# A change to a kernel

A Trainium2 kernel in raw Bass. Each change is traced through the code before it is run; then its result is given, and at the end why.

## The inputs

From the reference program:

~~~python
D_MODEL = 1024
BATCH = 1
SEQ = 512
DEPTH = 1
DEC_BATCH = 8
DEC_SEQ = 4
PAST_LEN = 1024
PAGE_SIZE = 128
D_CONV = D_MODEL // 2
CONV_W = 31
N_HEADS = 16
HEAD_DIM = D_MODEL // N_HEADS
N_KV_HEADS = 4
KV_GROUP = N_HEADS // N_KV_HEADS
IDX_HEADS = 8
IDX_DIM = 64
TOPK_MAX = 256
Q_BLOCK = 128
ROPE_THETA = 500000.0
ROPE_FRAC = 4
PEER_HEADS = 8
PEER_NKEYS = 128
PEER_N_EXPERTS = PEER_NKEYS * PEER_NKEYS
PEER_DQ = 128
PEER_TOPK = 16
PEER_BLOCK = 128
ALPHA = (2.0 * DEPTH) ** 0.25
BETA = (8.0 * DEPTH) ** -0.25
LN_EPS = 1e-5
kernel_name = 'gated_conformer_dsa_peer_decoder_step'
_gather_rows = jax.vmap(lambda a, i: jnp.take(a, i, axis=0))
_drawn_inputs = setup_inputs
def setup_inputs(seed: int = 0) -> dict:
    key = jax.random.key(seed)
    ks = jax.random.split(key, 24)
    n_pages = PAST_LEN // PAGE_SIZE
    n_used = DEC_BATCH * n_pages
    n_pool = n_used + max(1, n_used // 4)
    nrm = lambda k, shape: jax.random.normal(k, shape, dtype=jnp.float32)
    sizes, _ = _proj_layout()
    col_scale = jnp.concatenate([jnp.full((s,), sc, dtype=jnp.float32) for s, sc in
                                 zip(sizes, (1.0, 1.0, 1.0, BETA, 1.0, 1.0, 1.0, 1.0, 1.0))])
    page_table = jax.random.permutation(ks[0], n_pool)[:n_used].reshape(DEC_BATCH, n_pages).astype(jnp.int32)
    return {
        'x_prompt': nrm(ks[1], (BATCH, SEQ, D_MODEL)),
        'x_sample': nrm(ks[2], (DEC_BATCH, DEC_SEQ, D_MODEL)),
        'cache_k': nrm(ks[3], (n_pool, PAGE_SIZE, N_KV_HEADS, HEAD_DIM)),
        'cache_v': nrm(ks[4], (n_pool, PAGE_SIZE, N_KV_HEADS, HEAD_DIM)) * BETA,
        'cache_kidx': nrm(ks[5], (n_pool, PAGE_SIZE, IDX_DIM)),
        'state_conv': nrm(ks[6], (DEC_BATCH, CONV_W - 1, D_CONV)) * 0.5,
        'page_table': page_table,
        'w_in': nrm(ks[7], (D_MODEL, sum(sizes))) * D_MODEL ** -0.5 * col_scale,
        'conv_w': nrm(ks[8], (CONV_W, D_CONV)) * CONV_W ** -0.5,
        'conv_b': nrm(ks[9], (D_CONV,)) * 0.01,
        'conv_ln_g': 1.0 + 0.05 * nrm(ks[10], (D_CONV,)),
        'conv_ln_b': 0.01 * nrm(ks[11], (D_CONV,)),
        'w_conv_out': nrm(ks[12], (D_CONV, D_MODEL)) * D_CONV ** -0.5 * BETA,
        'w_out': nrm(ks[13], (D_MODEL, D_MODEL)) * D_MODEL ** -0.5 * BETA,
        'ln1_g': 1.0 + 0.05 * nrm(ks[14], (D_MODEL,)),
        'ln1_b': 0.01 * nrm(ks[15], (D_MODEL,)),
        'peer_w_query': nrm(ks[16], (D_MODEL, PEER_HEADS, PEER_DQ)) * D_MODEL ** -0.5,
        'peer_keys1': nrm(ks[17], (PEER_HEADS, PEER_NKEYS, PEER_DQ // 2)) * (PEER_DQ // 2) ** -0.5,
        'peer_keys2': nrm(ks[18], (PEER_HEADS, PEER_NKEYS, PEER_DQ // 2)) * (PEER_DQ // 2) ** -0.5,
        'peer_u': nrm(ks[19], (PEER_N_EXPERTS, D_MODEL)) * D_MODEL ** -0.5,
        'peer_v': nrm(ks[20], (PEER_N_EXPERTS, D_MODEL)) * BETA,
        'ln2_g': 1.0 + 0.05 * nrm(ks[21], (D_MODEL,)),
        'ln2_b': 0.01 * nrm(ks[22], (D_MODEL,)),
    }
def setup_inputs(seed=0):
    import zlib
    import numpy as np
    out = dict(_drawn_inputs(seed))
    spreads = {}
    factors = {'conv_b': 4.539, 'conv_ln_b': 6.29, 'ln2_b': 5.67}
    for name, (base, spread) in spreads.items():
        noise = np.random.default_rng([zlib.crc32(name.encode()), seed]).standard_normal(out[name].shape)
        drawn = base * np.exp(spread * noise) if base else spread * noise
        out[name] = __import__('jax').numpy.asarray(drawn.astype(out[name].dtype))
    for name, factor in factors.items():
        out[name] = (out[name] * factor).astype(out[name].dtype)
    return out
~~~

## The kernel

This version passes the check below. Parts that the changes do not touch are left out, as marked.

~~~python
from contextlib import ExitStack
import numpy as np
import concourse.bass as bass
from concourse import mybir
F32 = mybir.dt.float32
U32 = mybir.dt.uint32
I32 = mybir.dt.int32
ALU = mybir.AluOpType
ACT = mybir.ActivationFunctionType
AX = mybir.AxisListType
P = 128
D_MODEL = 1024
SEQ = 512
N_TILES = SEQ // P
DEC_BATCH, DEC_SEQ = 8, 4
N_SAMPLE = DEC_BATCH * DEC_SEQ
N_TOKENS = SEQ + N_SAMPLE
PAST_LEN, PAGE = 1024, 128
N_PAGES = PAST_LEN // PAGE
N_POOL = 80
D_CONV, CONV_W = 512, 31
N_HEADS, HEAD_DIM, N_KV = 16, 64, 4
KV_GROUP = N_HEADS // N_KV
D_KV = N_KV * HEAD_DIM
IDX_HEADS, IDX_DIM = 8, 64
ROPE_THETA, ROPE_DIM = 500000.0, 16
TOPK_PROMPT = min(256, SEQ // 4)
L_SAMPLE = PAST_LEN + DEC_SEQ
TOPK_SAMPLE = min(256, L_SAMPLE // 4)
PEER_HEADS, PEER_NKEYS, PEER_DQ, PEER_TOPK = 8, 128, 128, 16
SLOTS = PEER_HEADS * PEER_TOPK
ALPHA = 2.0 ** 0.25
LN_EPS = 1e-5
ATT_SCALE = HEAD_DIM ** -0.5
IDX_SCALE = (IDX_HEADS * IDX_DIM) ** -0.5
KC = D_MODEL // P
CC = D_CONV // P
MASKED = -1.0e30
TAKEN = -3.0e38
TAKEN_LIMIT = -2.0e38
Z_A, Z_B = 0, D_CONV
Z_Q = Z_B + D_CONV
Z_K = Z_Q + N_HEADS * HEAD_DIM
Z_QI = Z_K + D_KV
Z_KI = Z_QI + IDX_HEADS * IDX_DIM
Z_V = Z_KI + IDX_DIM
Z_WI = Z_V + D_KV
Z_GC = Z_WI + IDX_HEADS
Z_GA = Z_GC + D_MODEL
Z_COLS = Z_GA + D_MODEL
N_ROT = (Z_V - Z_Q) // HEAD_DIM
HEAD_AT = [(2 * (i // 8) + i % 2) * KV_GROUP + i // 2 % KV_GROUP for i in range(N_HEADS)]
BLK = 512
N_BLK = Z_COLS // BLK
BLK_REST = Z_COLS - N_BLK * BLK
RING = 4
CONV_PARAMS = CONV_W + 3
QB = 2 * DEC_SEQ
def build(nc, io):
    with ExitStack() as ctx:
        _build(nc, io, ctx)
def _build(nc, io, ctx):
    class Chain:
        def __init__(self, eng, semaphore):
            self.eng, self.sem, self.n = eng, semaphore, 0
        def restart(self):
            self.until(self.n)
            self.eng.sem_clear(self.sem)
            self.n = 0
        def mark(self, ins):
            ins.then_inc(self.sem, 1)
            self.n += 1
            return self.n
        def until(self, n):
            self.eng.wait_ge(self.sem, n)
        def link(self, ins):
            self.until(self.mark(ins))
    def sb(name, cols, parts=P, dt=F32):
        return ctx.enter_context(nc.sbuf_tensor(name, [parts, cols], dt))
    w_conv_out = sb("w_conv_out_s", CC * D_MODEL)
    w_out = sb("w_out_s", KC * D_MODEL)
    w_query = sb("w_query_s", KC * D_MODEL)
    peer_keys = sb("peer_keys_s", PEER_HEADS * PEER_NKEYS)
    ident = sb("ident_s", P)
    conv_p = sb("conv_p", CC * CONV_PARAMS)
# ... lines 86 to 103 left out
    U_COLS = CC * (P + CONV_W - 1)
# ... lines 105 to 110 left out
    late = sb("late", 2 * D_MODEL + RING * P + 6 * SLOTS)
# ... lines 112 to 122 left out
    bank = [ctx.enter_context(nc.psum_tensor(f"bank{i}", [P, BLK], F32)) for i in range(4)]
    acc = ctx.enter_context(nc.psum_tensor("acc", [P, D_MODEL], F32))
    wide = ctx.enter_context(nc.psum_tensor("wide", [P, D_MODEL], F32))
    s_bank = bank[0:2]
    t_bank = bank[2:4]
    zs = nc.dram_tensor("z_rows", (N_TILES + 1, P, Z_COLS), F32, kind="Internal").ap()
    att_s = nc.dram_tensor("att_sample", (DEC_BATCH, P, HEAD_DIM), F32, kind="Internal").ap()
    e_s = nc.dram_tensor("e_sample", (N_SAMPLE, SLOTS), U32, kind="Internal").ap()
    g_s = nc.dram_tensor("g_sample", (N_SAMPLE, SLOTS), F32, kind="Internal").ap()
    h_s = nc.dram_tensor("h_sample", (N_SAMPLE, D_MODEL), F32, kind="Internal").ap()
# ... lines 133 to 191 left out
    def sem(name):
        return ctx.enter_context(nc.semaphore(name))
    xT_in = sem("xT_in")
    xT_b_in = sem("xT_b_in")
    xT_c_in = sem("xT_c_in")
    w_in = [sem("w_in0"), sem("w_in1")]
    w_in_b = [sem("w_in_b0"), sem("w_in_b1")]
    w_in_c = [sem("w_in_c0"), sem("w_in_c1")]
    consts_in = sem("consts_in")
    projected = sem("projected")
    z_copied = sem("z_copied")
    z_stored = [sem(f"z_stored{k}") for k in range(2)]
    projected_b = sem("projected_b")
    z_copied_b = sem("z_copied_b")
    z_stored_b = sem("z_stored_b")
    projected_c = sem("projected_c")
    z_copied_c = sem("z_copied_c")
    z_stored_c = sem("z_stored_c")
    half_used = sem("half_used")
# ... lines 211 to 257 left out
    hu_read = sem("hu_read")
# ... lines 259 to 297 left out
    K_COLS = L_SAMPLE
# ... lines 299 to 326 left out
    def wait_apart(eng, semaphore, value):
        eng.wait_ge(semaphore, value)
        eng.sem_inc(passed, 1)
    S_T = N_TILES
    block = ctx.enter_context(nc.Block())
    GROUPS = 9
    LAG = 6
    N_STEPS = SLOTS + LAG
    N_GROUPS_B = 2 * (N_BLK + 1)
    STEP_B, STEP_C = 1.0 / N_GROUPS_B, 0.9 / N_GROUPS_B
    half_at = {int((k - 1) * STEP_C * N_STEPS) + 2: k for k in range(2, 2 * N_BLK + 2)}
    Q_SLOTS = SLOTS // 4
    AT_IDX, AT_TOPK, AT_ATT, AT_TAIL, AT_PEER = 0.05, 0.09, 0.20, 0.48, 0.71
    HEAD_STEP = (AT_TAIL - AT_ATT) / N_HEADS
    AT_S_SUM, AT_S_TOPK, AT_S_ATT, AT_S_TAIL = 0.04, 0.28, 0.66, 1.36
    S_IDX_STEP = (AT_S_TOPK - AT_S_SUM) / DEC_BATCH
    S_ATT_STEP = (AT_S_TAIL - AT_S_ATT) / DEC_BATCH
    def tail_at(x, n):
        return x if n == P else AT_S_TAIL + (x - AT_TAIL) * (2.0 - AT_S_TAIL) / (1.0 - AT_TAIL)
    class Strand:
        def __init__(self, pieces):
            self.pieces = pieces
            self.at = next(pieces, None)
        def step(self):
            self.at = next(self.pieces, None)
    def weave(front, slots, upto=None):
        while slots.at is not None or (front.at is not None and (upto is None or front.at < upto)):
            if slots.at is None or (front.at is not None and front.at < slots.at and (upto is None or front.at < upto)):
                front.step()
            else:
                slots.step()
    def nothing():
        return Strand(iter(()))
    @block.sync
    def _(sp):
        sp.dma_start(xT_a, io["xT_a"]).then_inc(xT_in, 16)
        for r in range(2):
            sp.dma_start(w_ring[:, r], io["w_in"][r]).then_inc(w_in[r], 16)
        with sp.Fori(1, N_BLK // 2) as i:
            for r in range(2):
                sp.wait_ge(projected, i * 2 + (r - 1))
                sp.dma_start(w_ring[:, r], io["w_in"][i * 2 + r]).then_inc(w_in[r], 16)
        sp.wait_ge(projected, N_BLK - 1)
        sp.dma_start(w_ring[:, 0, :, 0:BLK_REST], io["w_in_rest"]).then_inc(w_in[0], 16)
        sp.dma_start(xT_b, io["xT_b"]).then_inc(xT_b_in, 16)
        for k in range(2):
            sp.wait_ge(z_stored[k], 16 * (N_BLK // 2 + 1) + 16 * (k < 1))
        def tile_loads(t, n):
            sp.wait_ge(routed, t + 1)
            sp.dma_start(zt[0:n, :], zs[t, 0:n, :]).then_inc(z_loaded, 16)
            sp.dma_start(rope[0:n, :], io["rope"][t, 0:n, :]).then_inc(z_loaded, 16)
        def norm_loads(t, n, x_rows):
            sp.wait_ge(hu_ready, t + 1)
            sp.dma_start(h_t[0:n, :], x_rows).then_inc(x_in, 16)
            sp.dma_start(ln_gb[0:n], io["ln1"].partition_broadcast(n)).then_inc(x_in, 16)
        def front(t):
            tile_loads(t, P)
            sp.dma_start(causal[:, :], io["causal"][t]).then_inc(z_loaded, 16)
            sp.wait_ge(u_ready, t + 1)
            sp.dma_start(io["conv_prompt"], zt[P - (CONV_W - 1):P, Z_A:Z_A + D_CONV]).then_inc(rows_out, 16)
            sp.wait_ge(roped, t + 1)
            sp.dma_start(io["k_prompt"][t], zt[:, Z_K:Z_K + D_KV]).then_inc(rows_out, 16)
            sp.dma_start(io["v_prompt"][t], zt[:, Z_V:Z_V + D_KV]).then_inc(rows_out, 16)
            sp.dma_start(io["kidx_prompt"][t], zt[:, Z_KI:Z_KI + IDX_DIM]).then_inc(rows_out, 16)
            sp.wait_ge(pv_mm, t * N_HEADS + N_HEADS)
            norm_loads(t, P, io["x_rows"][t])
        def finish(t, n, total, out):
            sp.wait_ge(summed, total)
            sp.dma_start(v_ring[0:n, 0:2, :], io["ln2"].partition_broadcast(n)).then_inc(ln2_in, 16)
            sp.wait_ge(y_ready, t + 1)
            sp.dma_start(out, v_ring[0:n, 2, :]).then_inc(y_stored, 16)
        def front_sample():
# ... lines 399 to 422 left out
            def page(b, j):
                at = b * N_PAGES + j
                return sp.value_load(page_s[0:1, at:at + 1], min_val=0, max_val=N_POOL - 1)
# ... lines 426 to 454 left out
            for b in range(DEC_BATCH):
                rows = att_s[b].rearrange("(h q) d -> q h d", q=QB)[0:DEC_SEQ]
                dst = zt[b * DEC_SEQ:(b + 1) * DEC_SEQ, Z_Q:Z_Q + D_MODEL].rearrange("q (h d) -> q h d", h=N_HEADS)
                sp.dma_start(dst, rows).then_inc(scratch_in, 16)
            norm_loads(S_T, n, io["x_rows"][S_T, 0:n, :])
        front(0)
        sp.wait_ge(projected_b, N_GROUPS_B)
        for j in range(2):
            sp.dma_start(xT_c[j], io[f"xT_c{j}"]).then_inc(xT_c_in, 16)
        sp.wait_ge(z_stored_b, 16 * N_GROUPS_B)
        front(1)
        sp.wait_ge(z_stored_c, 16 * N_GROUPS_B)
        with sp.Fori(1, N_TILES - 1) as t:
            front(t + 1)
# ... lines 469 to 488 left out
        sp.wait_ge(y_stored, 16 * (N_TILES + 2))
        sp.wait_ge(rows_out, 64 * N_TILES + 80)
    @block.gpsimd
    def _(pool):
        for dst in (uT, kT, kiT, vrows):
            nc.gpsimd.memset(dst, 0.0).then_inc(s_zero, 1)
        nc.gpsimd.memset(zero, 0.0).then_inc(s_zero, 1)
        for s_ in (eu_ready, gu_ready):
            pool.sem_inc(s_, 1)
        pool.wait_ge(w_in[1], 16)
        for dst, src in ((ident, "ident"), (conv_p, "conv_params"), (w_conv_out, "w_conv_out"), (w_out, "w_out"),
                         (w_query, "w_query"), (peer_keys, "peer_keys")):
            pool.dma_start(dst[:, :], io[src]).then_inc(consts_in, 16)
        pool.dma_start(iota16, io["iota16"]).then_inc(consts_in, 16)
        pool.dma_start(quarter, io["quarter"]).then_inc(consts_in, 16)
        pool.wait_ge(s_zero, 5)
        def keep_values(t):
            pool.wait_ge(z_loaded, 48 * t + 48)
            nc.gpsimd.tensor_copy(v3[:, t, :], zt[:, Z_V:Z_V + D_KV]).then_inc(v_kept, 1)
        def hand_over(u, v):
            if v is not None:
                pool.wait_ge(dotted, v * SLOTS + SLOTS + RING)
                wait_apart(pool, summed, v * SLOTS + RING)
                nc.gpsimd.tensor_copy(e_v, e_u).then_inc(ev_ready, 1)
                wait_apart(pool, ev_ready, v + 1)
            if u is not None:
                wait_apart(pool, routed, u + 2)
                nc.gpsimd.tensor_copy(e_u, eidx[:, :]).then_inc(eu_ready, 1)
                if v is not None:
                    wait_apart(pool, weighted, v + 1)
                nc.gpsimd.tensor_copy(g_u, gate[:, :]).then_inc(gu_ready, 1)
                wait_apart(pool, eu_ready, u + 2)
        def fetch(ring, place, table, numbers, s, done):
            offs = bass.IndirectOffsetOnAxis(ap=numbers[:, s:s + 1], axis=0)
            nc.gpsimd.indirect_dma_start(ring[:, place, :], None, table, offs).then_inc(done[place], 16)
        def fetch_u(u, s):
            wait_apart(pool, dotted, u * SLOTS + s + 1)
            fetch(u_ring, s % RING, io["peer_u"], e_u, s, u_in)
        def fetch_v(v, s):
            if s == 0:
                pool.wait_ge(y_stored, v * 16 + 16)
            wait_apart(pool, summed, v * SLOTS + s + 1)
            fetch(v_ring, s % RING, io["peer_v"], e_v, s, v_in)
        def fetches(u, v, n):
            for s in range(n + LAG):
                if u is not None and s < n:
                    fetch_u(u, s)
                if v is not None and s >= LAG:
                    fetch_v(v, s - LAG)
        keep_values(0)
        pool.wait_ge(projected, N_BLK + 1)
        for i in range(N_BLK + 1):
            if i >= 2:
                pool.wait_ge(projected_b, 2 * (i - 1))
            dst, src = (w_ring[:, i % 2], io["w_in"][i]) if i < N_BLK else (w_ring[:, i % 2, :, 0:BLK_REST],
                                                                            io["w_in_rest"])
            pool.dma_start(dst, src).then_inc(w_in_b[i % 2], 16)
        pool.wait_ge(projected_b, N_GROUPS_B)
        def fetch_half(k):
            i, half = k // 2, k % 2
            if i >= 1:
                if half == 0:
                    pool.wait_ge(half_used, i)
                else:
                    pool.wait_ge(projected_c, 2 * i)
            rows = slice(KC // 2 * half, KC // 2 * (half + 1))
            if i < N_BLK:
                pool.dma_start(w_halves[:, half], io["w_in"][i][:, rows, :]).then_inc(w_in_c[half], 16)
            else:
                pool.dma_start(w_halves[:, half, :, 0:BLK_REST], io["w_in_rest"][:, rows, :]).then_inc(w_in_c[half], 16)
        fetch_half(0)
        fetch_half(1)
        hand_over(0, None)
        for s in range(SLOTS):
            if s in half_at:
                fetch_half(half_at[s])
            fetch_u(0, s)
            if s == 6:
                keep_values(1)
        with pool.Fori(1, N_TILES - 1) as t:
            hand_over(t, t - 1)
            for s in range(N_STEPS):
                if s < SLOTS:
                    fetch_u(t, s)
# ... lines 573 to 599 left out
    def _(act):
# ... lines 601 to 606 left out
        def store_block(i, r, width):
            act.wait_ge(projected, i * 2 + (r + 1))
            act.wait_ge(z_stored[r], i * 16 + 16)
            nc.scalar.copy(z_stage[:, r, 0:width], bank[r][:, 0:width]).then_inc(z_copied, 1)
            act.wait_ge(z_copied, i * 2 + (r + 3))
            act.dma_start(zs[0, :, bass.ds(i * (2 * BLK) + r * BLK, width)],
                          z_stage[:, r, 0:width]).then_inc(z_stored[r], 16)
# ... lines 614 to 616 left out
        store_block(N_BLK // 2, 0, BLK_REST)
        def store_blocks(first, at, ready, copied, stored):
            for g in range(N_GROUPS_B):
                yield at(g)
                i, t = g // 2, first + g % 2
                n = P if t < S_T else N_SAMPLE
                width = BLK if i < N_BLK else BLK_REST
                act.wait_ge(ready, g + 1)
                if g:
                    act.wait_ge(stored, 16 * g)
                nc.scalar.copy(z_stage_b[0:n, 0:width], acc[0:n, g % 2 * BLK:g % 2 * BLK + width]).then_inc(copied, 1)
                act.wait_ge(copied, g + 1)
                act.dma_start(zs[t, 0:n, i * BLK:i * BLK + width], z_stage_b[0:n, 0:width]).then_inc(stored, 16)
        def gates(t, n):
            act.wait_ge(z_loaded, 48 * t + 48)
            nc.scalar.activation(zt[0:n, Z_B:Z_B + D_CONV], zt[0:n, Z_B:Z_B + D_CONV], ACT.Sigmoid).then_inc(sig_b, 1)
            nc.scalar.activation(zt[0:n, Z_GC:], zt[0:n, Z_GC:], ACT.Sigmoid).then_inc(gates_ready, 1)
        def copy_group(g, dst, src):
            act.wait_ge(transposed, g + 1)
            nc.scalar.copy(dst, src).then_inc(t_copied, 1)
        def deviation(number, n):
            act.wait_ge(var_ready, number + 1)
            nc.scalar.activation(rstd[0:n, :], mean_var[0:n, 1:2], ACT.Sqrt).then_inc(std_ready, 1)
        def tail(t, n):
# ... lines 641 to 661 left out
            for r in range(2):
                yield tail_at(0.675 + 0.023 * r, n)
                act.wait_ge(pq_mm, 2 * t + r + 1)
                nc.scalar.copy(qhT[:, 4 * r:4 * r + 4, 0:n], quarters(s_bank[r])).then_inc(pq_copied, 1)
            act.wait_ge(rows_out, 64 * t + 64 if n == P else 64 * t + 80)
            for j in range(4):
                yield tail_at(0.705, n)
# ... lines 669 to 675 left out
            nc.scalar.activation(gate[0:n, :], logits[0:n, :], ACT.Exp).then_inc(exp_ready, 1)
        def front(t):
            yield 0.0
            gates(t, P)
            here = bass.ds(t * P, P)
            t_view = [b[:, :].rearrange("p (c n) -> p c n", c=4) for b in t_bank]
            yield 0.025
            copy_group(t * GROUPS, kT3[:, :, here], t_view[0][0:HEAD_DIM])
            copy_group(t * GROUPS + 1, kiT[0:IDX_DIM, here], t_bank[1][0:IDX_DIM, 0:P])
            for g in range(2):
                yield 0.03
                copy_group(t * GROUPS + 2 + g, qiT3[:, 4 * g:4 * g + 4, :], t_view[g % 2][0:IDX_DIM])
            for g in range(4):
                yield 0.035 + 0.002 * g
                copy_group(t * GROUPS + 4 + g, qT3[:, 4 * g:4 * g + 4, :], t_view[g % 2][0:HEAD_DIM])
            chain.link(nc.scalar.copy(uT3[:, :, 0:CONV_W - 1], uT3[:, :, P:P + CONV_W - 1]))
            chain.restart()
            copy_group(t * GROUPS + 8, uT3[:, :, CONV_W - 1:], t_view[0])
            for h in range(IDX_HEADS):
                yield AT_IDX + 0.005 * h + 0.001
                act.wait_ge(idx_mm, t * IDX_HEADS + h + 1)
                if h >= 2:
                    act.wait_ge(idx_used, t * IDX_HEADS + h - 1)
                nc.scalar.activation(sc2[:, h % 2, :], s_bank[h % 2][:, :], ACT.Relu).then_inc(idx_relu, 1)
            def exp(h):
                act.wait_ge(maxed, t * N_HEADS + h + 1)
                nc.scalar.activation(sc2[:, h % 2, :], sc2[:, h % 2, :], ACT.Exp, bias=neg_max[:, h:h + 1],
                                     scale=ATT_SCALE, accum_out=row_sum[:, HEAD_AT[h]:HEAD_AT[h] + 1]).then_inc(exped, 1)
            yield AT_ATT
            exp(0)
            for h in range(N_HEADS):
                if h + 1 < N_HEADS:
                    yield AT_ATT + (h + 1) * HEAD_STEP
                    exp(h + 1)
                yield AT_ATT + (h + 1.05) * HEAD_STEP
                act.wait_ge(p_trans, t * N_HEADS + h + 1)
                if h >= 2:
                    act.wait_ge(pv_mm, t * N_HEADS + h - 1)
                nc.scalar.copy(pt2[:, h % 2, :], t_bank[h % 2][:, :]).then_inc(p_copied, 1)
            yield from tail(t, P)
        def front_sample():
# ... lines 717 to 755 left out
            for b in range(DEC_BATCH):
# ... lines 757 to 773 left out
                for j, (src, lo, hi) in enumerate(((t_bank[1], 0, 4), (wide[:, 0:BLK], 4, 8))):
                    yield at + (0.6 + 0.05 * j) * S_ATT_STEP
                    act.wait_ge(s_pt, b * 3 + j + 1)
                    nc.scalar.copy(smp_pt[:, lo:hi, :], src[:, :].rearrange("p (t n) -> p t n", t=4)).then_inc(s_ptc, 1)
                act.wait_ge(s_pt, b * 3 + 3)
                nc.scalar.copy(smp_pt[0:DEC_SEQ, 8, :], wide[0:DEC_SEQ, BLK:BLK + P]).then_inc(s_ptc, 1)
            yield from tail(S_T, n)
        def hand_over(u, v, n=SLOTS, total=None):
            if v is not None:
                act.wait_ge(dotted, v * SLOTS + SLOTS + RING if total is None else total)
                nc.scalar.activation(gelu_a[:, 0:n], dots[:, 0:n], ACT.Gelu).then_inc(gelued, 1)
            if u is not None:
                act.wait_ge(routed, u + 2)
                if v is not None:
                    act.wait_ge(hu_read, v + 1)
                nc.scalar.copy(h_u, h_t).then_inc(hu_ready, 1)
            if v is not None:
                act.wait_ge(weighted, v + 1)
        def diagonals(v, n, lag, m, weights_id):
            for s in range(n):
                yield (s + lag - 1) / N_STEPS
                act.wait_ge(summed, v * SLOTS + s + 1)
                nc.scalar.activation(dg[:, s % RING, 0:m], weights_id, ACT.Copy,
                                     scale=w_v[:, s:s + 1]).then_inc(diag_ready, 1)
        def finish(v, n):
            act.wait_ge(var2_ready, v + 1)
            nc.scalar.activation(f_rstd[0:n, :], f_mean_var[0:n, 1:2], ACT.Sqrt).then_inc(std2_ready, 1)
        act.wait_ge(consts_in, 128)
        act.wait_ge(s_zero, 5)
        weave(Strand(front(0)), Strand(store_blocks(1, lambda g: (g + 1.4) * STEP_B, projected_b, z_copied_b, z_stored_b)))
        hand_over(0, None)
        act.wait_ge(z_stored_b, 16 * N_GROUPS_B)
        weave(Strand(front(1)), Strand(store_blocks(3, lambda g: (g + 1.6 - 0.5 * (g % 2)) * STEP_C,
                                                     projected_c, z_copied_c, z_stored_c)))
        with act.Fori(1, N_TILES - 1) as t:
            hand_over(t, t - 1)
            weave(Strand(front(t + 1)), Strand(diagonals(t - 1, SLOTS, LAG, P, ident[:, :])))
            finish(t - 1, P)
        hand_over(N_TILES - 1, N_TILES - 2)
        sample = Strand(front_sample())
        weave(sample, Strand(diagonals(N_TILES - 2, SLOTS, LAG, P, ident[:, :])), 1.0)
        finish(N_TILES - 2, P)
        hand_over(None, N_TILES - 1)
        weave(sample, Strand(1 + x for x in diagonals(N_TILES - 1, SLOTS, 0, P, ident[:, :])))
        finish(N_TILES - 1, P)
        hand_over(None, S_T, Q_SLOTS, S_T * SLOTS + Q_SLOTS + RING)
        weave(nothing(), Strand(diagonals(S_T, Q_SLOTS, 0, N_SAMPLE, quarter)))
        finish(S_T, N_SAMPLE)
    @block.tensor
    def _(pe):
        def project(i, r, width):
            pe.wait_ge(z_copied, i * 2 + (r + 1))
            for c in range(KC):
                last = nc.tensor.matmul(bank[r][:, 0:width], xT_a[:, c, :], w_ring[:, r, c, 0:width], start=(c == 0),
                                        stop=(c == KC - 1))
            last.then_inc(projected, 1)
        pe.wait_ge(xT_in, 16)
        with pe.Fori(0, N_BLK // 2) as i:
            for r in range(2):
                pe.wait_ge(w_in[r], i * 16 + 16)
                project(i, r, BLK)
        pe.wait_ge(w_in[0], 16 * (N_BLK // 2) + 16)
        project(N_BLK // 2, 0, BLK_REST)
        def project_b():
            pe.wait_ge(xT_b_in, 16)
            for g in range(N_GROUPS_B):
                i, t = g // 2, g % 2
                width = BLK if i < N_BLK else BLK_REST
                yield g * STEP_B
                pe.wait_ge(w_in_b[i % 2], 16 * (i // 2) + 16)
                if g >= 2:
                    pe.wait_ge(z_copied_b, g - 1)
                for c in range(KC):
                    if c == KC // 2:
                        yield (g + 0.5) * STEP_B
                    last = nc.tensor.matmul(acc[:, g % 2 * BLK:g % 2 * BLK + width], xT_b[:, c, t * P:(t + 1) * P],
                                            w_ring[:, i % 2, c, 0:width], start=(c == 0), stop=(c == KC - 1))
                last.then_inc(projected_b, 1)
        def project_c():
            for k in range(2 * (N_BLK + 1)):
                i, half = k // 2, k % 2
                width = BLK if i < N_BLK else BLK_REST
                yield k * STEP_C
                if k == 0:
                    pe.wait_ge(xT_c_in, 32)
                    pe.wait_ge(z_copied_b, N_GROUPS_B)
                pe.wait_ge(w_in_c[half], 16 * i + 16)
                for j, n in enumerate((P, N_SAMPLE)):
                    if j:
                        yield (k + 0.5) * STEP_C
                    if half == 0 and i:
                        pe.wait_ge(z_copied_c, 2 * (i - 1) + j + 1)
                    for c in range(KC // 2):
                        last = nc.tensor.matmul(acc[0:n, j * BLK:j * BLK + width], xT_c[j][:, KC // 2 * half + c, :],
                                                w_halves[:, half, c, 0:width], start=(half == 0 and c == 0),
                                                stop=(half == 1 and c == KC // 2 - 1))
                    if half == 1:
                        last.then_inc(projected_c, 1)
                if half == 0:
                    last.then_inc(half_used, 1)
        def transpose_group(dst, parts, n, width):
            for i, part in enumerate(parts):
                last = nc.tensor.transpose(dst[0:width, i * n:(i + 1) * n], part, ident[0:n, 0:n])
            last.then_inc(transposed, 1)
        def product(dst, n, lhs, rhs, chunks, done, lo, hi):
            for half in range(2):
                for c in range(chunks):
                    yield lo + (hi - lo) * (half * chunks + c) / (2 * chunks)
                    last = nc.tensor.matmul(dst[0:n, half * BLK:(half + 1) * BLK], lhs[:, c, 0:n],
                                            rhs[:, c, half * BLK:(half + 1) * BLK], start=(c == 0),
                                            stop=(c == chunks - 1))
            last.then_inc(done, 1)
        def halves(src, n, done):
            for r in range(2):
                for c in range(4):
                    last = nc.tensor.transpose(t_bank[r][:, c * P:c * P + n], src[0:n, (4 * r + c) * P:(4 * r + c + 1) * P],
                                               ident[0:n, 0:n])
                last.then_inc(done, 1)
        def tail(t, n):
            yield tail_at(0.482, n)
            pe.wait_ge(conv_done, t + 1)
            for c in range(CC):
                last = nc.tensor.transpose(t_bank[0][0:n, c * P:(c + 1) * P],
                                           ca3[:, c, :] if n == P else smp_acc[:, c, :], ident[:, :])
            last.then_inc(conv_t, 1)
            yield tail_at(0.497, n)
            pe.wait_ge(conv_normed, t + 1)
            for c in range(CC):
                last = nc.tensor.transpose(t_bank[1][:, c * P:c * P + n], conv_n[0:n, c * P:(c + 1) * P],
                                           ident[0:n, 0:n])
            last.then_inc(conv_t2, 1)
            yield tail_at(0.507, n)
            pe.wait_ge(conv_act, t + 1)
            pe.wait_ge(att_ready, t + 1)
            yield from product(wide, n, cy3, wco, CC, conv_mm, tail_at(0.51, n), tail_at(0.537, n))
            yield tail_at(0.549, n)
            pe.wait_ge(merged, t + 1)
            halves(zt[:, Z_GC:Z_GC + D_MODEL], n, m_trans)
            yield tail_at(0.558, n)
            pe.wait_ge(m_copied, 2 * t + 2)
            yield from product(wide, n, aT3, wou, KC, out_mm, tail_at(0.56, n), tail_at(0.618, n))
            yield tail_at(0.638, n)
            pe.wait_ge(h_ready, t + 1)
            halves(h_t, n, h_trans)
# ... lines 918 to 929 left out
            for j in range(4):
# ... lines 931 to 935 left out
                last.then_inc(key_mm, 1)
        def front(t):
            here = t * GROUPS
            heads = lambda col, k: [zt[:, col + HEAD_DIM * (4 * k + i):col + HEAD_DIM * (4 * k + i + 1)] for i in range(4)]
            yield 0.02
            wait_apart(pe, roped, t + 1)
            transpose_group(t_bank[0], heads(Z_K, 0), P, HEAD_DIM)
            transpose_group(t_bank[1], [zt[:, Z_KI:Z_KI + IDX_DIM]], P, IDX_DIM)
            for g in range(2):
                yield 0.028
                wait_apart(pe, t_copied, here + 1 + g)
                transpose_group(t_bank[g % 2], heads(Z_QI, g), P, IDX_DIM)
            for g in range(4):
                yield 0.034 + 0.002 * g
                wait_apart(pe, t_copied, here + 3 + g)
                transpose_group(t_bank[g % 2], heads(Z_Q, g), P, HEAD_DIM)
            yield 0.043
            wait_apart(pe, t_copied, here + 7)
            transpose_group(t_bank[0], [zt[:, Z_A + P * c:Z_A + P * (c + 1)] for c in range(CC)], P, P)
            for h in range(IDX_HEADS):
                yield AT_IDX + 0.005 * h
                if h >= 2:
                    pe.wait_ge(idx_relu, t * IDX_HEADS + h - 1)
                nc.tensor.matmul(s_bank[h % 2][:, :], qiT3[:, h, :], kiT[0:IDX_DIM, :], start=True,
                                 stop=True).then_inc(idx_mm, 1)
            yield AT_TOPK
            pe.wait_ge(t_copied, here + 9)
            pe.wait_ge(idx_relu, t * IDX_HEADS + IDX_HEADS)
            def scores(h):
                if h >= 2:
                    pe.wait_ge(maxed, t * N_HEADS + h - 1)
                nc.tensor.matmul(s_bank[h % 2][:, :], qT3[:, h, :], kT3[:, HEAD_AT[h] // KV_GROUP, :], start=True,
                                 stop=True).then_inc(qk_mm, 1)
            scores(0)
            scores(1)
            yield AT_ATT + 0.5 * HEAD_STEP
            pe.wait_ge(v_kept, t + 1)
            for h in range(N_HEADS):
                yield AT_ATT + (h + 0.9) * HEAD_STEP
                wait_apart(pe, exped, t * N_HEADS + h + 1)
                if h >= 2:
                    pe.wait_ge(p_copied, t * N_HEADS + h - 1)
                for j in range(N_TILES):
                    last = nc.tensor.transpose(t_bank[h % 2][:, j * P:(j + 1) * P], sc2[:, h % 2, j * P:(j + 1) * P],
                                               ident[:, :])
                last.then_inc(p_trans, 1)
                if h + 2 < N_HEADS:
                    scores(h + 2)
                yield AT_ATT + (h + 1.2) * HEAD_STEP
                pe.wait_ge(p_copied, t * N_HEADS + h + 1)
                for j in range(N_TILES):
                    o, g = HEAD_AT[h], HEAD_AT[h] // KV_GROUP
                    last = nc.tensor.matmul(wide[:, o * HEAD_DIM:(o + 1) * HEAD_DIM], pt2[:, h % 2, j * P:(j + 1) * P],
                                            v3[:, j, g * HEAD_DIM:(g + 1) * HEAD_DIM], start=(j == 0),
                                            stop=(j == N_TILES - 1))
                last.then_inc(pv_mm, 1)
            yield from tail(t, P)
        def front_sample():
# ... lines 994 to 1031 left out
            for b in range(DEC_BATCH):
# ... lines 1033 to 1049 left out
                for dst, lo in ((t_bank[1], 0), (wide, 4)):
# ... lines 1051 to 1053 left out
                    last.then_inc(s_pt, 1)
                nc.tensor.transpose(wide[0:DEC_SEQ, BLK:BLK + P], smp_p[:, PAST_LEN:], ident[:, :]).then_inc(s_pt, 1)
                yield at + 0.7 * S_ATT_STEP
                pe.wait_ge(s_ptc, b * 3 + 3)
                pe.wait_ge(kv_in, 144 * b + 144)
                pe.wait_ge(s_o, b + 1)
                for j in range(N_PAGES + 1):
                    rows = P if j < N_PAGES else DEC_SEQ
                    last = nc.tensor.matmul(wide[:, BLK:BLK + D_KV], smp_pt[0:rows, j, :], smp_v[0:rows, j, :],
                                            start=(j == 0), stop=(j == N_PAGES))
                last.then_inc(s_pv, 1)
            yield from tail(S_T, n)
        def experts(v, n, lag, m):
            for s in range(n):
                yield (s + lag) / N_STEPS
                if s == 0:
                    pe.wait_ge(acc_taken, v + 1)
                    for half in range(2):
                        nc.tensor.matmul(acc[0:m, half * BLK:(half + 1) * BLK], zero[:, 0:m], wou[:, half, 0:BLK],
                                         start=True, stop=False, skip_group_check=True)
                pe.wait_ge(v_in[s % RING], v * (16 * SLOTS // RING) + s // RING * 16 + 16)
                pe.wait_ge(diag_ready, v * SLOTS + s + 1)
                for half in range(2):
                    last = nc.tensor.matmul(acc[0:m, half * BLK:(half + 1) * BLK], dg[:, s % RING, 0:m],
                                            v_ring[:, s % RING, half * BLK:(half + 1) * BLK], start=False,
                                            stop=False, skip_group_check=True)
                last.then_inc(summed, 1)
        pe.sem_inc(summed, RING)
        pe.wait_ge(consts_in, 128)
        pe.wait_ge(s_zero, 5)
        weave(Strand(front(0)), Strand(project_b()))
        weave(Strand(front(1)), Strand(project_c()))
        with pe.Fori(1, N_TILES - 1) as t:
            weave(Strand(front(t + 1)), Strand(experts(t - 1, SLOTS, LAG, P)))
        sample = Strand(front_sample())
        weave(sample, Strand(experts(N_TILES - 2, SLOTS, LAG, P)), 1.0)
        weave(sample, Strand(1 + x for x in experts(N_TILES - 1, SLOTS, 0, P)))
        weave(nothing(), Strand(experts(S_T, Q_SLOTS, 0, N_SAMPLE)))
    @block.vector
    def _(dve):
        chain = Chain(dve, dve_chain)
        V = nc.vector
# ... lines 1096 to 1111 left out
        def take_top(values, rounds, lo, hi):
            top = top8[0:values.shape[0], :]
            for k in range(rounds):
                yield lo + (hi - lo) * k / rounds
                chain.link(V.max(top, values))
                if k % 2 == 0 and values.shape[1] > BLK:
                    yield lo + (hi - lo) * (k + 0.5) / rounds
                chain.link(V.match_replace(values, top, values, TAKEN))
        def norm(dst, src, n, width, number, second=False):
            st, mv, rs = (f_stats, f_mean_var, f_rstd) if second else (stats, mean_var, rstd)
            k = width // BLK
            for i in range(k):
                m = chain.mark(V.bn_stats(st[0:n, 6 * i:6 * i + 6], src[0:n, i * BLK:(i + 1) * BLK]))
            chain.until(m)
            chain.link(V.bn_aggr(mv[0:n, :], st[0:n, 0:6 * k]))
            V.tensor_scalar(mv[0:n, 1:2], mv[0:n, 1:2], LN_EPS, None,
                            ALU.add).then_inc(var2_ready if second else var_ready, 1)
            dve.wait_ge(std2_ready if second else std_ready, number + 1)
            chain.link(V.reciprocal(rs[0:n, :], rs[0:n, :]))
            return V.tensor_scalar(dst[0:n, :], src[0:n, 0:width], mv[0:n, 0:1], rs[0:n, :], ALU.subtract, ALU.mult)
        def tail(t, n):
# ... lines 1133 to 1208 left out
            V.tensor_tensor(g3, g3, g_inv[0:n, :].unsqueeze(2).to_broadcast([n, PEER_HEADS, PEER_TOPK]),
                            ALU.mult).then_inc(routed, 1)
        def front(t):
            yield 0.0
            rotate(t, P)
            yield AT_IDX
            chain.link(V.tensor_scalar(wi_s[:, :], zt[:, Z_WI:Z_WI + IDX_HEADS], IDX_SCALE, None, ALU.mult))
            for h in range(IDX_HEADS):
                yield AT_IDX + 0.005 * h + 0.002
                dve.wait_ge(idx_relu, t * IDX_HEADS + h + 1)
                V.scalar_tensor_tensor(score[:, :], sc2[:, h % 2, :], wi_s[:, h:h + 1],
                                       causal[:, :] if h == 0 else score[:, :], ALU.mult, ALU.add).then_inc(idx_used, 1)
                wait_apart(dve, idx_used, t * IDX_HEADS + h + 1)
            yield from take_top(score, TOPK_PROMPT // 8, AT_TOPK + 0.005, AT_ATT - 0.01)
            chain.link(V.tensor_scalar(bias[:, :], score[:, :], TAKEN_LIMIT, MASKED, ALU.is_gt, ALU.mult))
            chain.link(V.tensor_tensor(bias[:, :], bias[:, :], causal[:, :], ALU.add))
            def tap(k):
                for c in range(CC):
                    src = uT3[:, c, k:k + P]
                    if k == 0:
                        ins = V.tensor_scalar(ca3[:, c, :], src, cp[:, c, 0:1], cp[:, c, CONV_W:CONV_W + 1], ALU.mult,
                                              ALU.add)
                    else:
                        chain.until(tapped[c])
                        ins = V.scalar_tensor_tensor(ca3[:, c, :], src, cp[:, c, k:k + 1], ca3[:, c, :], ALU.mult,
                                                     ALU.add)
                    tapped[c] = chain.mark(ins)
            tapped = [0] * CC
            for h in range(N_HEADS):
                yield AT_ATT + (h - 0.5) * HEAD_STEP
                if h >= 2:
                    dve.wait_ge(p_trans, t * N_HEADS + h - 1)
                wait_apart(dve, qk_mm, t * N_HEADS + h + 1)
                chain.link(V.tensor_tensor_reduce(out=sc2[:, h % 2, :], in0=s_bank[h % 2][:, :], in1=bias[:, :],
                                                  scale=1.0, scalar=TAKEN, op0=ALU.add, op1=ALU.max,
                                                  accum_out=row_max[:, h:h + 1]))
                V.tensor_scalar(neg_max[:, h:h + 1], row_max[:, h:h + 1], -ATT_SCALE, None,
                                ALU.mult).then_inc(maxed, 1)
                if h == 0:
                    dve.wait_ge(t_copied, t * GROUPS + GROUPS)
                for k in range(2 * h, min(2 * h + 2, CONV_W)):
                    yield AT_ATT + (h - 0.4 + 0.4 * (k % 2)) * HEAD_STEP
                    tap(k)
            chain.until(max(tapped))
            V.nop().then_inc(conv_done, 1)
            yield AT_TAIL + 0.001
            dve.wait_ge(pv_mm, t * N_HEADS + N_HEADS)
            chain.link(V.reciprocal(row_inv[:, :], row_sum[:, :]))
            V.tensor_tensor(zt[:, Z_Q:Z_Q + D_MODEL].rearrange("p (h d) -> p h d", h=N_HEADS),
                            wide[:, :].rearrange("p (h d) -> p h d", h=N_HEADS),
                            row_inv[:, :].unsqueeze(2).to_broadcast([P, N_HEADS, HEAD_DIM]),
                            ALU.mult).then_inc(att_ready, 1)
            yield from tail(t, P)
# ... lines 1262 to 1268 left out
            def weights_of(b):
                dve.wait_ge(s_idx_sum, b + 1)
                V.tensor_scalar(smp_wb[b % 2], smp_sel[:, b, :], smp_wi[:, b:b + 1], IDX_SCALE, ALU.mult,
                                ALU.mult).then_inc(s_wsel, 1)
# ... lines 1273 to 1320 left out
        def keep_h(v, m):
            V.tensor_scalar(y_v[0:m, :], h_u[0:m, :], ALPHA, None, ALU.mult).then_inc(hu_read, 1)
        def weigh(v, n):
            dve.wait_ge(gelued, v + 1)
            if not (isinstance(v, int) and v == S_T):
                dve.wait_ge(gu_ready, v + 2)
            dve.wait_ge(summed, v * SLOTS + RING)
            V.tensor_tensor(w_v[:, 0:n], gelu_a[:, 0:n], g_u[:, 0:n], ALU.mult).then_inc(weighted, 1)
        def products(u, n):
            for s in range(n):
                yield s / N_STEPS
                if s == 0 and not (isinstance(u, int) and u == S_T):
                    dve.wait_ge(hu_ready, u + 2)
                dve.wait_ge(u_in[s % RING], u * (16 * SLOTS // RING) + s // RING * 16 + 16)
                V.tensor_tensor_reduce(out=u_ring[:, s % RING, :], in0=u_ring[:, s % RING, :], in1=h_u, scale=1.0,
                                       scalar=0.0, op0=ALU.mult, op1=ALU.add,
                                       accum_out=dots[:, s:s + 1]).then_inc(dotted, 1)
        def finish(v, n, total):
            y = v_ring[0:n, 2, :]
            chain.restart()
            dve.wait_ge(summed, total)
            V.tensor_tensor(y, y_v[0:n, :], acc[0:n, :], ALU.add).then_inc(acc_taken, 1)
            wait_apart(dve, acc_taken, v + 2)
            chain.link(norm(v_ring[:, 2, :], v_ring[:, 2, :], n, D_MODEL, v, True))
            dve.wait_ge(ln2_in, 16 * v + 16)
            chain.link(V.tensor_tensor(y, y, v_ring[0:n, 0, :], ALU.mult))
            V.tensor_tensor(y, y, v_ring[0:n, 1, :], ALU.add).then_inc(y_ready, 1)
            chain.restart()
        dve.sem_inc(dotted, RING)
        dve.sem_inc(acc_taken, 1)
        dve.sem_inc(routed, 1)
        dve.wait_ge(consts_in, 128)
        weave(Strand(front(0)), nothing())
        chain.restart()
        weave(Strand(front(1)), Strand(products(0, SLOTS)))
        chain.restart()
        with dve.Fori(1, N_TILES - 1) as t:
            keep_h(t - 1, P)
            weigh(t - 1, SLOTS)
            weave(Strand(front(t + 1)), Strand(products(t, SLOTS)))
            finish(t - 1, P, t * SLOTS + RING)
        keep_h(N_TILES - 2, P)
        weigh(N_TILES - 2, SLOTS)
        sample = Strand(front_sample())
        weave(sample, Strand(products(N_TILES - 1, SLOTS)), 1.0)
        finish(N_TILES - 2, P, (N_TILES - 1) * SLOTS + RING)
        keep_h(N_TILES - 1, P)
        weigh(N_TILES - 1, SLOTS)
        weave(sample, nothing())
        finish(N_TILES - 1, P, N_TILES * SLOTS + RING)
        dve.wait_ge(scratch_in, 16 * 20)
        weave(nothing(), Strand(products(S_T, Q_SLOTS)))
        keep_h(S_T, N_SAMPLE)
        weigh(S_T, Q_SLOTS)
        finish(S_T, N_SAMPLE, S_T * SLOTS + Q_SLOTS + RING)
def _rope_tables():
    half = ROPE_DIM // 2
    inv = np.power(np.float32(ROPE_THETA), -np.arange(half, dtype=np.float32) / np.float32(half)).astype(np.float32)
    pos = np.zeros((N_TILES + 1, P), np.float32)
    pos[:N_TILES] = np.arange(SEQ).reshape(N_TILES, P)
    pos[N_TILES, :N_SAMPLE] = PAST_LEN + np.arange(N_SAMPLE) % DEC_SEQ
    angle = (pos[:, :, None] * inv).astype(np.float32)
    cos, sin = np.cos(angle), np.sin(angle)
    return np.concatenate([cos, cos, -sin, sin], -1).astype(np.float32)
def kernel(**inputs):
# ... lines 1386 to 1389 left out
    def chunks(w):
        c = w.shape[0] // P
        return np.ascontiguousarray(w.reshape(c, P, -1).transpose(1, 0, 2).reshape(P, -1))
# ... lines 1393 to 1406 left out
    conv_params = np.concatenate([a["conv_w"], a["conv_b"][None], a["conv_ln_g"][None], a["conv_ln_b"][None]], 0).T
# ... lines 1408 to 1417 left out
    def tokens_T(lo, hi):
        return chunks(np.ascontiguousarray(tokens[lo:hi].T)).reshape(P, KC, -1)
    arrays = {
# ... lines 1421 to 1440 left out
        "iota16": np.tile(np.arange(PEER_TOPK, dtype=f), (P, 1)),
        "quarter": np.tile(np.eye(N_SAMPLE, dtype=f), (4, 1)),
# ... lines 1443 to 1465 left out
    io = {}
    for name, array in arrays.items():
        io[name] = nc.dram_tensor(name, array.shape, mybir.dt.from_np(array.dtype), kind="ExternalInput").ap()
    for name, shape in outputs.items():
        io[name] = nc.dram_tensor(name, shape, F32, kind="ExternalOutput").ap()
# ... lines 1471 to 1485 left out
~~~

## The check

Each version is built for the chip and then run in the instruction-level simulator with its race detector on. The run must end, and the outputs must be finite and agree with the reference within bounds. A version can fail by a data race, a semaphore race, a deadlock, NaN or inf, wrong values, a read of memory that it has not written, or a refusal by the build. The simulator fills memory that was never written with NaN and refuses most reads of bytes that still belong to an earlier tile. The race detector takes semaphore waits and drains, with what follows from them, as order. Queue order serves between TensorE's matmuls and transposes, except in the row-tile case below; on another engine it does not order a compute instruction's write after an earlier compute instruction's read, whatever the distance. It also counts as data races, when nothing orders them, two engines on one PSUM bank and 32-partition quadrant, reads included; two matmuls from different row tiles of one tiling mode into one bank and quadrant; and two Pool instructions in which different Q7 cores both read or both write the same 16 partitions, the cores being counted from each operand's start partition. A wait on an engine's compute instruction covers its earlier compute instructions. Most reads of SBUF or PSUM bytes last written under another tensor's name are refused, padding included.

## Change 1, to the kernel above

~~~diff
--- before.py
+++ after.py
@@ -198,6 +198,7 @@
     w_in_b = [sem("w_in_b0"), sem("w_in_b1")]
     w_in_c = [sem("w_in_c0"), sem("w_in_c1")]
     consts_in = sem("consts_in")
+    weights_in = sem("weights_in")
     projected = sem("projected")
     z_copied = sem("z_copied")
     z_stored = [sem(f"z_stored{k}") for k in range(2)]
@@ -333,9 +334,8 @@
     LAG = 6
     N_STEPS = SLOTS + LAG
     N_GROUPS_B = 2 * (N_BLK + 1)
-    STEP_B, STEP_C = 1.0 / N_GROUPS_B, 0.9 / N_GROUPS_B
-    half_at = {int((k - 1) * STEP_C * N_STEPS) + 2: k for k in range(2, 2 * N_BLK + 2)}
     Q_SLOTS = SLOTS // 4
+    PROJ_EARLY = 0.6
     AT_IDX, AT_TOPK, AT_ATT, AT_TAIL, AT_PEER = 0.05, 0.09, 0.20, 0.48, 0.71
     HEAD_STEP = (AT_TAIL - AT_ATT) / N_HEADS
     AT_S_SUM, AT_S_TOPK, AT_S_ATT, AT_S_TAIL = 0.04, 0.28, 0.66, 1.36
@@ -343,6 +343,11 @@
     S_ATT_STEP = (AT_S_TAIL - AT_S_ATT) / DEC_BATCH
     def tail_at(x, n):
         return x if n == P else AT_S_TAIL + (x - AT_TAIL) * (2.0 - AT_S_TAIL) / (1.0 - AT_TAIL)
+    def group_at(g, last=1.0):
+        x = g / N_GROUPS_B
+        return x / PROJ_EARLY * AT_TAIL if x < PROJ_EARLY else \
+            AT_PEER + (x - PROJ_EARLY) / (1 - PROJ_EARLY) * (last - AT_PEER)
+    half_at = {int(group_at(k - 1, 0.95) * N_STEPS) + 2: k for k in range(2, 2 * N_BLK + 2)}
     class Strand:
         def __init__(self, pieces):
             self.pieces = pieces
@@ -495,9 +500,7 @@
         nc.gpsimd.memset(zero, 0.0).then_inc(s_zero, 1)
         for s_ in (eu_ready, gu_ready):
             pool.sem_inc(s_, 1)
-        pool.wait_ge(w_in[1], 16)
-        for dst, src in ((ident, "ident"), (conv_p, "conv_params"), (w_conv_out, "w_conv_out"), (w_out, "w_out"),
-                         (w_query, "w_query"), (peer_keys, "peer_keys")):
+        for dst, src in ((ident, "ident"), (conv_p, "conv_params")):
             pool.dma_start(dst[:, :], io[src]).then_inc(consts_in, 16)
         pool.dma_start(iota16, io["iota16"]).then_inc(consts_in, 16)
         pool.dma_start(quarter, io["quarter"]).then_inc(consts_in, 16)
@@ -537,12 +540,17 @@
                     fetch_v(v, s - LAG)
         keep_values(0)
         pool.wait_ge(projected, N_BLK + 1)
+        later_weights = {1: (w_conv_out, "w_conv_out"), 2: (w_out, "w_out"), 4: (w_query, "w_query"),
+                         5: (peer_keys, "peer_keys")}
         for i in range(N_BLK + 1):
             if i >= 2:
                 pool.wait_ge(projected_b, 2 * (i - 1))
             dst, src = (w_ring[:, i % 2], io["w_in"][i]) if i < N_BLK else (w_ring[:, i % 2, :, 0:BLK_REST],
                                                                             io["w_in_rest"])
             pool.dma_start(dst, src).then_inc(w_in_b[i % 2], 16)
+            if i in later_weights:
+                dst, src = later_weights[i]
+                pool.dma_start(dst[:, :], io[src]).then_inc(weights_in, 16)
         pool.wait_ge(projected_b, N_GROUPS_B)
         def fetch_half(k):
             i, half = k // 2, k % 2
@@ -798,12 +806,12 @@
         def finish(v, n):
             act.wait_ge(var2_ready, v + 1)
             nc.scalar.activation(f_rstd[0:n, :], f_mean_var[0:n, 1:2], ACT.Sqrt).then_inc(std2_ready, 1)
-        act.wait_ge(consts_in, 128)
+        act.wait_ge(consts_in, 64)
         act.wait_ge(s_zero, 5)
-        weave(Strand(front(0)), Strand(store_blocks(1, lambda g: (g + 1.4) * STEP_B, projected_b, z_copied_b, z_stored_b)))
+        weave(Strand(front(0)), Strand(store_blocks(1, lambda g: group_at(g + 1.4), projected_b, z_copied_b, z_stored_b)))
         hand_over(0, None)
         act.wait_ge(z_stored_b, 16 * N_GROUPS_B)
-        weave(Strand(front(1)), Strand(store_blocks(3, lambda g: (g + 1.6 - 0.5 * (g % 2)) * STEP_C,
+        weave(Strand(front(1)), Strand(store_blocks(3, lambda g: group_at(g + 1.6 - 0.5 * (g % 2), 0.95),
                                                      projected_c, z_copied_c, z_stored_c)))
         with act.Fori(1, N_TILES - 1) as t:
             hand_over(t, t - 1)
@@ -839,13 +847,13 @@
             for g in range(N_GROUPS_B):
                 i, t = g // 2, g % 2
                 width = BLK if i < N_BLK else BLK_REST
-                yield g * STEP_B
+                yield group_at(g)
                 pe.wait_ge(w_in_b[i % 2], 16 * (i // 2) + 16)
                 if g >= 2:
                     pe.wait_ge(z_copied_b, g - 1)
                 for c in range(KC):
                     if c == KC // 2:
-                        yield (g + 0.5) * STEP_B
+                        yield group_at(g + 0.5)
                     last = nc.tensor.matmul(acc[:, g % 2 * BLK:g % 2 * BLK + width], xT_b[:, c, t * P:(t + 1) * P],
                                             w_ring[:, i % 2, c, 0:width], start=(c == 0), stop=(c == KC - 1))
                 last.then_inc(projected_b, 1)
@@ -853,14 +861,14 @@
             for k in range(2 * (N_BLK + 1)):
                 i, half = k // 2, k % 2
                 width = BLK if i < N_BLK else BLK_REST
-                yield k * STEP_C
+                yield group_at(k, 0.95)
                 if k == 0:
                     pe.wait_ge(xT_c_in, 32)
                     pe.wait_ge(z_copied_b, N_GROUPS_B)
                 pe.wait_ge(w_in_c[half], 16 * i + 16)
                 for j, n in enumerate((P, N_SAMPLE)):
                     if j:
-                        yield (k + 0.5) * STEP_C
+                        yield group_at(k + 0.5, 0.95)
                     if half == 0 and i:
                         pe.wait_ge(z_copied_c, 2 * (i - 1) + j + 1)
                     for c in range(KC // 2):
@@ -905,6 +913,8 @@
             yield tail_at(0.507, n)
             pe.wait_ge(conv_act, t + 1)
             pe.wait_ge(att_ready, t + 1)
+            if isinstance(t, int) and t == 0:
+                pe.wait_ge(weights_in, 64)
             yield from product(wide, n, cy3, wco, CC, conv_mm, tail_at(0.51, n), tail_at(0.537, n))
             yield tail_at(0.549, n)
             pe.wait_ge(merged, t + 1)
@@ -1079,7 +1089,7 @@
                                             stop=False, skip_group_check=True)
                 last.then_inc(summed, 1)
         pe.sem_inc(summed, RING)
-        pe.wait_ge(consts_in, 128)
+        pe.wait_ge(consts_in, 64)
         pe.wait_ge(s_zero, 5)
         weave(Strand(front(0)), Strand(project_b()))
         weave(Strand(front(1)), Strand(project_c()))
@@ -1349,10 +1359,11 @@
         dve.sem_inc(dotted, RING)
         dve.sem_inc(acc_taken, 1)
         dve.sem_inc(routed, 1)
-        dve.wait_ge(consts_in, 128)
+        dve.wait_ge(consts_in, 64)
         weave(Strand(front(0)), nothing())
         chain.restart()
         weave(Strand(front(1)), Strand(products(0, SLOTS)))
+        dve.wait_ge(projected_c, N_GROUPS_B)
         chain.restart()
         with dve.Fori(1, N_TILES - 1) as t:
             keep_h(t - 1, P)
~~~

### Trace

1. Hunks, in order.
 - New semaphore `weights_in`.
 - `STEP_B` and `STEP_C` go. `PROJ_EARLY`, `group_at` and a new `half_at` replace them.
 - Pool start: `pool.wait_ge(w_in[1], 16)` and four of the eight constant DMAs go. `consts_in` now totals 64.
 - Pool project-b loop: the four weight DMAs are issued at i = 1, 2, 4, 5 on `weights_in`.
 - ACT: `consts_in` 64, and new positions for both `store_blocks` calls (acc, z_stage_b, z_copied_b/c, z_stored_b/c).
 - PE: new positions in `project_b` and `project_c`; `weights_in, 64` in `tail` at t == 0; `consts_in` 64.
 - DVE: `consts_in` 64, and a new `dve.wait_ge(projected_c, N_GROUPS_B)` after the second weave.

2. Constants. Z_COLS = 5192, so N_BLK = 10, BLK_REST = 72, N_GROUPS_B = 22, N_STEPS = 134. The early branch of `group_at` holds for g < 13.2. It gives g * 0.03636, so 13 maps to 0.4727. Above that, with last = 1.0, 13.4 maps to 0.7166, 13.5 to 0.7199, 14 to 0.7364 and 22.4 to 1.013. The function increases and has one jump, from 0.48 to 0.71. Every name it uses is defined above it. No printed use of `STEP_B` or `STEP_C` remains; the left-out lines cannot be checked for one.

3. `consts_in`. The DMAs left are ident, conv_p, iota16 and quarter: 4 * 16 = 64. The three printed waits ask for 64, the full total, so no partial count is taken as completion. This agrees with the Trainium skill's DMA page, where only the full count says that the data landed. The removed wait on `w_in[1]` guarded no bytes that these four writes touch in the printed code. It waited for the arrival of `w_ring[:, 1]`, and no printed line ties ident or conv_p to that ring.

4. Who reads the four moved weights before they land? PE reads `wco` in `product(... cy3, wco ...)`, then `wou`, then query and keys later in `tail`. `front(0)` ahead of `tail` reads only ident, zt, `sc2` and copied operands. The first read in PE's program is the `conv_mm` product, directly behind `pe.wait_ge(weights_in, 64)`. In `front(0)` t is a Python int, so the wait is emitted. The zeroing matmul in `experts` reads `wou`, but in a later weave. Four increments of 16 make 64, nothing clears them, and all later PE reads follow that wait. The query and key lines are partly left out; as part of `tail` they lie behind the same wait.

5. Can PE reach that wait before Pool can issue the last weight? The i = 5 load of peer_keys follows `pool.wait_ge(projected_b, 8)`, which needs groups 0..7. The second half of group 7 sits at group_at(7.5) = 0.2727, and the weights wait is at 0.507. For i = 2 the need is projected_b 2, and for i = 4 it is 6; both are earlier. Pool ahead of this needs z_loaded 48 and projected 11, and neither depends on the weights. No cycle forms.

6. ACT against PE in project b. PE group g waits z_copied_b >= g - 1, which is the store of g - 2. That store sits at group_at(g - 0.6).
 - g = 2: store 0 at 1.4, group at 2.
 - g = 13, at the jump: store 11 is at 12.4, or 0.4509, and group 13 begins at 0.4727.
 - g = 14: store 12 is at 13.4, or 0.7166, and the group is at 0.7364.
 - g = 21: store 19 is at 20.4, ahead of 21.

 Store g waits for the group whose second half is at g + 0.5, also earlier. A monotone map keeps all of these orders, so the jump does not invert any pair.

7. Group 13 has c = 0..3 at 0.4727 and c = 4..7 at 0.7199, with the whole tail product between. Does anything disturb its partial sum? It lives in `acc[:, 512:1024]`. The tail writes t_bank and wide in the printed lines. The Trainium skill says that a start flag clears bits only in its own bank and written quadrants. ACT does not read that bank until projected_b reaches 14. The sum survives.

8. Project c, with last 0.95. Group (i, 0) completes at k = 2i + 1, and its store is at 2i + 1.6; the next writer of that bank is at 2i + 2 and waits for it. Group (i, 1) completes at 2i + 1.5, its store is at 2i + 2.1, and the next writer is at 2i + 2.5. At the jump (i = 6): PE 13 in the early part, 13.5 in the late part, store 12 at 13.6 = 0.7209, next writer at 14. Last: PE 21.5 at 0.936, store 21 at 22.1 = 0.9527. The order holds.

9. `half_at` keys. Could two k share a step, or could one fall off the loop? The spacing is 4.87 steps early and 0.0273 * 134 = 3.65 late, so integer parts differ. k = 2 gives int(4.87) + 2 = 6. k = 21 gives group_at(20, 0.95) = 0.8955, so at most step 122, below SLOTS = 128. All of k = 2..21 are issued.

10. Pool waits inside that loop. `fetch_half(2i)` waits half_used i, whose PE work is at 2i - 1.5, and it is placed at 2i - 1. `fetch_half(2i+1)` waits projected_c 2i, with PE work at 2i - 0.5, placed at 2i. In the other direction, PE at k needs a Pool step s near group_at(k-1) * 134 + 2. That step needs DVE products only through s - 4, which lies below group_at(k-1). At s = 6 the half load now precedes `keep_values(1)`. It needs only half_used 1, from PE work at 0.018, before PE's front wait at 0.02. No loop closes.

11. The new DVE wait. PE's 22nd increment needs ACT copies and Pool halves. Pool's steps need `dotted` values that DVE has issued before this wait. The wait is therefore satisfiable. It orders `keep_h(0)` and its y_v write behind every project_c operand read. Pool's first `fetch_v` into v_ring follows `weighted` 1, which DVE raises after this wait, so those writes are ordered too. The SBUF overlays are left out; nothing printed contradicts this.

12. acc after project c. The first `experts` write comes at 6/134 = 0.045 in the Fori. PE's `roped` wait at 0.02 comes first. It depends on zt loads behind `sp.wait_ge(z_stored_c, 352)`, hence behind ACT's last acc read. ACT's hand_over and dg writes come after its own projected_c 22 wait.

13. Weighing. The riskiest new accesses are PE's weight reads, closed by `pe.wait_ge(weights_in, 64)`, and the DVE write after the later project_c, closed by the new `projected_c` wait. What remains open is an unseen `consts_in` wait of 128 or an overlay in the left-out lines. The forecast is a pass.

Verdict before the run: it passes the check (chance of passing: 88 in 100).

### Result

The version passed the check.

## Why change 1 passed

A near version failed with a data race:

~~~text
RaceCondition: Single-core race (core 0)
WRITE(late) without proper synchronization with prior op READ(late) which is PE instruction #1051, but this WRITE is only synchronized with PE instructions through #1050.
Prior Instruction I-10543 :  PE Matmult wait:S[z_copied_c]>=19 out=[dt.float32@acc_set:[[1024, 128], [1, 72]]] in=[dt.float32@rings_set+4096:[[8192, 128], [1, 72]], dt.float32@late_set:[[3328, 128], [1, 128]]] start_tensor_calc=True stop_tensor_calc=False tile_size=(128, 128) tile_position=(0, 0) 
[cut]
~~~

From that version to this one:

~~~diff
--- before.py
+++ after.py
@@ -1364,4 +1364,5 @@
         chain.restart()
         weave(Strand(front(1)), Strand(products(0, SLOTS)))
+        dve.wait_ge(projected_c, N_GROUPS_B)
         chain.restart()
         with dve.Fori(1, N_TILES - 1) as t:
~~~

The weak point is the handover of `late`. `project_c` reads `xT_c` there, and DVE writes into the same tensor once its second weave ends.

The message's matmul has `wait:S[z_copied_c]>=19` and width 72. That is `2 * (i - 1) + j + 1` with i = 10, j = 0, so it is the first matmul of k = 20. The near version lacked only `dve.wait_ge(projected_c, N_GROUPS_B)`.

Without that line, the printed chain to DVE is `fetch_half(21)` waiting for `projected_c` 20, then Pool's later `fetch_u`, then `u_in`. It ends with k = 19, which fits "only synchronized with PE instructions through #1050". The DVE write is likely `y_v` in `keep_h(0)`. The message does not name it, and the overlay is left out.

In the kernel before the change the last store sat at 21 + 1.1 = 22.1 steps of 0.9/22, or 0.904. There, likely, a later ACT or PE increment in `tail` that DVE awaits covered `projected_c` 22. The new map moves that store to 0.953, and those tail lines are left out.

The added wait asks for 22, the count of the last matmul. By the check's stated rule, a wait on an engine's compute instruction covers its earlier compute instructions, so all reads of `late` by `project_c` are ordered.

On a chip. No chip run of this version is shown, and a pass in the simulator leaves that open.

The trace in hindsight. The forecast was right. Step 11 decided it: the new wait is satisfiable and puts `keep_h(0)` and its `y_v` write behind every operand read of `project_c`. Recounting the positions, semaphore totals and half-load steps finds nothing different. Step 11 rested on left-out overlays and step 4 partly on left-out tail lines. The result settles for the simulator the two doubts kept open in step 13, an unseen `consts_in` wait of 128 and an unseen overlay, and also step 2's doubt about a leftover `STEP_B` or `STEP_C`.

To carry over. When interleaved work on one engine is moved later in a shared schedule, check every buffer its last instructions read, and find the wait that covers the final count, not the last but one, before another engine reuses those bytes.
